# A change to a kernel

A Trainium2 kernel in raw Bass. Each change is traced through the code before it is run; then its result is given, and at the end why.

## The inputs

From the reference program:

~~~python
D_MODEL = 1024
BATCH = 1
SEQ = 512
DEPTH = 1
N_HEADS = 8
QK_NOPE_DIM = 64
QK_ROPE_DIM = 32
V_HEAD_DIM = 64
Q_LORA_RANK = 256
KV_LORA_RANK = 128
ATTN_WIDTH = N_HEADS * V_HEAD_DIM
CONV_WIDTH = 512
CONV_K = 3
N_BRANCH = 2
BRANCH_WIDTH = 512
D_FF = 2816
N_SUB = 3
ROPE_THETA = 10000.0
Q_BLOCK = 128
EPS = 1e-6
IN_COLS = Q_LORA_RANK + KV_LORA_RANK + QK_ROPE_DIM + 3 * CONV_WIDTH + N_BRANCH * D_MODEL
GRID_W = 64
CTX_LEN = 256
D_FOURIER = 256
FOURIER_GROUPS = 4
D_CONV = 256
CONV_WIDTH_2 = 31
N_NA_HEADS = 8
NA_HEAD_DIM = 64
D_NA = N_NA_HEADS * NA_HEAD_DIM
WIN_ROWS = 8
WIN_COLS = 16
QKV_START = D_FOURIER + 2 * D_CONV
KV_START = QKV_START + D_NA
D_IN = QKV_START + 3 * D_NA
D_MIX = D_FOURIER + D_CONV + D_NA
D_FF_2 = 4 * D_MODEL
N_MOD = 6
RMS_EPS = 1e-6
LN_EPS = 1e-5
_drawn_inputs = setup_inputs
def setup_inputs(seed=0):
    out = dict(first_inputs(seed))
    for name, value in second_inputs(seed + 1).items():
        if name != "x":
            out[name + "_2"] = value
    return out
def setup_inputs(seed=0):
    import zlib
    import numpy as np
    out = dict(_drawn_inputs(seed))
    spreads = {}
    factors = {'b_ada': 2.979,
     'q_a_norm': 8.0,
     'kv_a_norm': 8.0,
     'q_norm_nope': 8.0,
     'k_norm_nope': 8.0,
     'q_norm_rope': 8.0,
     'k_norm_rope': 8.0,
     'norm1_g_2': 4.511,
     'conv_dw_b_2': 30.781,
     'conv_norm_g_2': 20.909,
     'conv_norm_b_2': 49.707,
     'conv_pw_b_2': 44.007,
     'na_rpb_2': 8.0,
     'norm2_g_2': 3.664}
    for name, (base, spread) in spreads.items():
        noise = np.random.default_rng([zlib.crc32(name.encode()), seed]).standard_normal(out[name].shape)
        drawn = base * np.exp(spread * noise) if base else spread * noise
        out[name] = __import__('jax').numpy.asarray(drawn.astype(out[name].dtype))
    for name, factor in factors.items():
        out[name] = (out[name] * factor).astype(out[name].dtype)
    return out
~~~

## The kernel

This version passes the check below. Parts that the changes do not touch are left out, as marked.

~~~python
import numpy as np
import concourse.bass as bass
from concourse import mybir
from contextlib import ExitStack, contextmanager
F32 = mybir.dt.float32
F32R = mybir.dt.float32r
I32 = mybir.dt.int32
ALU = mybir.AluOpType
ACT = mybir.ActivationFunctionType
AX = mybir.AxisListType
P = 128
D = 1024
KC = D // P
S = 512
TT = S // P
CTX = 256
FF = 2816
EPS, LN_EPS = 1e-6, 1e-5
H = 8
DN, DR, DV = 64, 32, 64
DQ = DN + DR
QR, KR = 256, 128
CW, CK = 512, 3
COLS, ROWS = 64, 8
WIN = 16
QC = 16
KW = 32
# ... lines 28 to 35 left out
DH = 64
# ... lines 37 to 40 left out
RING = 4
LEAD = 3
STRIP = KC * P
GEM = 256
GEM_RING = 4
# ... lines 46 to 48 left out
U_FFN0 = 0
# ... lines 50 to 52 left out
U_BRANCH = U_GATE + 16
U_OUT = U_BRANCH + KC
U_FFN1 = U_OUT + KC
U_CTX = U_FFN1 + FFN_STRIPS
U_IN2 = U_CTX + 8
U_OUT2 = U_IN2 + 18
U_MLP = U_OUT2 + KC
MLP_PARTS = 4
STRIPS = U_MLP + MLP_PARTS * 2 * KC
V_NORM, V_N1G, V_N2G, V_FIN = 0, 24, 32, 40
V_QA, V_KVA, V_DWB, V_LNG, V_LNB, V_PWB, V_CONV, V_ROWS = 48, 50, 51, 53, 55, 57, 59, 71
# ... lines 64 to 66 left out
class Tally:
    def __init__(self, sem):
        self.sem, self.n, self.it, self.per, self.start = sem, 0, None, 0, 0
    def enter(self, it, per):
        self.it, self.per, self.start = it, per, self.n
    def leave(self, times):
        assert self.n == self.start + self.per, (self.sem, self.n, self.start, self.per)
        self.n, self.it = self.start + self.per * times, None
    def add(self, k=1):
        self.n += k
        return self.n if self.it is None else self.it * self.per + self.n
@contextmanager
def loop(eng, times, *tallies):
    if times == 1:
        yield 0
        return
    with eng.Fori(0, times) as it:
        for t, per in tallies:
            t.enter(it, per)
        yield it
        for t, per in tallies:
            t.leave(times)
def block_pair_kernel(nc, a, out):
    with ExitStack() as ctx:
# ... lines 91 to 101 left out
        H_HI = sb("H_HI", [P, KC * S], F32R)
        H_LO = sb("H_LO", [P, KC * S], F32R)
        place[0] += 64
        A_HI = sb("A_HI", [P, KC * S], F32R)
        A_LO = sb("A_LO", [P, KC * S], F32R)
        RAW = sb("RAW", [P, RING * STRIP])
        W_HI = sb("W_HI", [P, RING * STRIP], F32R)
        W_LO = sb("W_LO", [P, RING * STRIP], F32R)
# ... lines 110 to 114 left out
        IDENT = sb("IDENT", [P, P])
        ONES = sb("ONES", [P, P])
        FLIP = sb("FLIP", [P, P])
        SUM32 = sb("SUM32", [P, 32])
        MOD = sb("MOD", [P, M_COLS])
        AMOD = sb("AMOD", [P, A_COLS])
        GHALF = sb("GHALF", [P, 3 * KC])
        CONST = sb("CONST", [P, 4])
        STAT = sb("STAT", [P, 256])
        FOLDED = sb("FOLDED", [P, M_COLS * 4])
        SQ = sb("SQ", [P, 2 * S])
# ... lines 126 to 129 left out
        RMS = sb("RMS", [P, 2 * TT])
        SG = sb("SG", [P, 2 * S], over=where["SQ"])
        HF = sb("HF", [P, 2 * S], over=where["UN"])
        SSUM = sb("SSUM", [P, S])
# ... lines 134 to 207 left out
        YT = sb("YT", [P, KC * S], over=where["H_HI"])
        YTOK = sb("YTOK", [P, TT * D], over=where["A_HI"])
        bank = [ctx.enter_context(nc.psum_tensor(f"bank{i}", [P, S], F32)) for i in range(8)]
# ... lines 211 to 219 left out
        gem_in = [sem(f"gem_in{i}") for i in range(GEM_RING)]
# ... lines 221 to 236 left out
        std_ready = sem("std_ready")
# ... lines 238 to 240 left out
        nhi_ready = sem("nhi_ready")
        h_ready = sem("h_ready")
        silu_ready = sem("silu_ready")
        ahi_ready = sem("ahi_ready")
        alo_ready = sem("alo_ready")
# ... lines 246 to 276 left out
        mhi_ready = sem("mhi_ready")
        mlo_ready = sem("mlo_ready")
# ... lines 279 to 311 left out
        mix_hi = sem("mix_hi")
        y_ready = sem("y_ready")
        y_turned = sem("y_turned")
        y_scaled = sem("y_scaled")
# ... lines 316 to 322 stand in the diff
            return t.rearrange("p (h d) -> p h d", h=H)
        def soft(n, i):
            return STAT[:, 128 + n % 4 * 3 + i:128 + n % 4 * 3 + i + 1]
        def by_rows(t):
# ... lines 327 to 329 left out
        def window_values(n):
            if n >= 8:
                return chunk(VC, n - 8)
            c, half = n // 2, n % 2
            return VW[:, half * 4 * S:(half + 1) * 4 * S].rearrange("p (t f) -> p t f", t=4)[:, :, c * P:(c + 1) * P]
# ... lines 335 to 337 left out
        def strip_of(t, slot):
            return t[:, slot * STRIP:(slot + 1) * STRIP]
        def rows_of(w):
            return w.rearrange("(k p) n -> p k n", p=P)
        w13 = [rows_of(a["ffn_w13"][0, f]) for f in range(2)]
# ... lines 343 to 345 left out
        w_ada, ada_2 = rows_of(a["w_ada"][0]), rows_of(a["ada_w_2"][0])
        w_in2, w_out2 = rows_of(a["w_in_2"][0]), rows_of(a["w_out_2"][0])
        w_mlp1, w_mlp2 = rows_of(a["mlp_w1_2"][0]), rows_of(a["mlp_w2_2"][0])
        def gem_ffn0(seq):
# ... lines 350 to 356 stand in the diff
        GEM_PLAN = [[(8, gem_ffn0(8), 4, gem_ffn0(16)), (8, gem_ffn0(20), 4, gem_ffn0(28)), (4, gem_ffn0(32), 0, None)],
                    [(8, gem_up1(0), 4, gem_down1(0)), (8, gem_up1(1), 4, gem_down1(1)), (0, None, 0, None)]]
        GEM_AFTER = (0, 2, 4, 6)
        def up_turn(ups, chunks):
            return 2 if not ups else GEM_RING if ups == chunks else chunks
        T_ADA = 9 * D // GEM
        T_2 = T_ADA + 6 * D // GEM
        rpb = nc.dram_tensor("rpb_padded", (2 * WIN + H * RPB_R * RPB_C,), F32, kind="Internal").ap()
        IN2_COLS = [c * P for c in (0, 1, 4, 2, 5, 3)] + [c * P for c in range(6, 18)]
        block = ctx.enter_context(nc.Block())
        @block.sync
        def _(sp):
            def load_strip(u, slot, src):
                dst = strip_of(RAW, slot)[:, 0:src.shape[1] * src.shape[2]]
                sp.wait_ge(lo_ready, u + 1)
                sp.dma_start(dst.rearrange("p (k n) -> p k n", k=src.shape[1]), src).then_inc(raw_in[slot], 16)
            def load_gem(slot, src):
                dst = GBUF[:, slot * KC * GEM:(slot + 1) * KC * GEM].rearrange("p (k n) -> p k n", k=KC)
                sp.dma_start(dst, src).then_inc(gem_in[slot], 16)
            def load_strips(u0, count, src):
                with loop(sp, count // RING) as it:
                    for j in range(RING):
                        load_strip(it * RING + (u0 + j), (u0 + j) % RING, src(it * RING + j))
            def load_gem_after(slot, seq, src):
                sp.wait_ge(gem_done, seq - (GEM_RING - 1))
                load_gem(slot, src)
            def load_ffn(u, f, seq, w13, w2, src):
# ... lines 384 to 395 stand in the diff
                        if downs and m in GEM_AFTER:
                            g = GEM_AFTER.index(m)
                            load_gem_after(g, seq + g, src(tile_down(0, g)))
                    u, seq = u + KC, seq + downs
            def rows(dst, names):
                at = 0
                for name in names:
# ... lines 403 to 405 left out
                    sp.dma_start(dst[at:at + n, :], flat.rearrange("(r p) -> r p", p=P)).then_inc(rows_in, 16)
                    at += n
# ... lines 408 to 411 left out
            with nc.allow_non_contiguous_dma(reason="1024 numbers, 8 to a partition"):
                for i, name in enumerate(("c", "c_2", "c_ctx_2")):
                    v = a[name] if len(a[name].shape) > 1 else a[name].unsqueeze(0)
                    sp.dma_start(CRAW[:, i * KC:(i + 1) * KC], v.rearrange("a (k p) -> p (a k)", p=P)).then_inc(cond_in, 16)
            for t in range(GEM_RING):
                load_gem(t, ada(t))
                if t < 3:
                    sp.dma_start(PBUF[:, t * KC * GEM:(t + 1) * KC * GEM].rearrange("p (k n) -> p k n", k=KC),
                                 ada(5 + t)).then_inc(pe_gem_in[t], 16)
                if t == 1:
                    rows(ROWS1, ["norm_w", "norm1_g_2", "norm2_g_2", "final_norm_g_2", "q_a_norm", "kv_a_norm", "conv_dw_b_2",
                                 "conv_norm_g_2", "conv_norm_b_2", "conv_pw_b_2", "conv_w"])
                    rows(ROWS2, ["b_ada", "ada_b_2"])
# ... lines 425 to 430 stand in the diff
                sp.dma_start(POS[:, :], a["positions"].rearrange("a (t p) -> p (a t)", p=P)).then_inc(head_in, 16)
            sp.dma_start(FREQ[:, :], a["rope_freq"]).then_inc(head_in, 16)
            sp.dma_start(CAUSAL[:, :], a["causal"]).then_inc(head_in, 16)
            flat = a["na_rpb_2"].rearrange("a h r c -> (a h r c)")
            n, pad = H * RPB_R * RPB_C, WIN
            for to, frm, size in ((pad, 0, n), (0, 0, pad), (pad + n, n - pad, pad)):
                sp.dma_start(rpb[to:to + size], flat[frm:frm + size]).then_inc(rpb_in, 16)
            at = 0
            for name, n in (("q_norm_nope", DN), ("k_norm_nope", DN), ("q_norm_rope", DR), ("k_norm_rope", DR)):
                sp.dma_start(HEADW[:, at:at + n], a[name].to_broadcast([P, n])).then_inc(head_in, 16)
                at += n
# ... lines 442 to 444 left out
            for part in (0, 2, 1):
                u = U_CONV + 4 * (0, 2, 1)[part]
                load_strips(u, 4, lambda m: w_in[:, :, i3 + part * CW + m * P:i3 + part * CW + (m + 1) * P])
                if part == 0:
                    sp.wait_ge(strip_done, U_LATENT + RING)
                    sp.dma_start(UQ[:, :].rearrange("p (k n) -> p k n", k=2), rows_of(a["w_uq"][0])).then_inc(up_in, 16)
                    sp.dma_start(UKV[:, :], a["w_ukv"][0]).then_inc(up_in, 16)
# ... lines 452 to 454 left out
            sp.wait_ge(mlo_ready, KC)
# ... lines 456 to 459 left out
            for s, col in enumerate(IN2_COLS):
                load_strip(U_IN2 + s, (U_IN2 + s) % RING, w_in2[:, :, col:col + P])
                if s == 8:
                    sp.wait_ge(strip_done, U_IN2 + 1 + RING)
# ... lines 464 to 466 left out
                    sp.dma_start(DFEAT[:, :], a["dft_feat"]).then_inc(table_in, 16)
                    sp.dma_start(MASK[:, :], a["near"].rearrange("p v k -> p (v k)")).then_inc(table_in, 16)
                    sp.dma_start(WF[:, :].rearrange("p (k n) -> p k n", k=2), rows_of(a["w_fourier_2"][0])).then_inc(table_in, 16)
                    sp.dma_start(PW[:, :].rearrange("p (k n) -> p k n", k=2), rows_of(a["conv_pw_w_2"][0])).then_inc(table_in, 16)
            load_strips(U_OUT2, RING, lambda m: w_out2[:, :, bass.ds(m * P, P)])
            sp.wait_ge(strip_done, U_OUT2 + RING)
            sp.wait_ge(rpb_in, 16 * 3)
            for r in range(ROWS):
                src = bass.AP(rpb.tensor, r * RPB_C, [[1, QC], [RPB_R * RPB_C, H], [1, SPAN_IN]])
                sp.dma_start(RPB[r * QC:(r + 1) * QC, 0:H * SPAN_IN].rearrange("p (h c) -> p h c", h=H), src).then_inc(table_in, 16)
# ... lines 477 to 481 left out
            for t in range(TT):
                sp.wait_ge(ytok_act, t + 1)
                sp.wait_ge(ytok_dve, t + 1)
                sp.dma_start(out[0, t * P:(t + 1) * P, :], YTOK[:, t * D:(t + 1) * D]).then_inc(out_done, 16)
            sp.wait_ge(out_done, 16 * TT)
        @block.gpsimd
        def _(pool):
            pool.memset(IDENT[:, :], 0.0).then_inc(pool_seq, 1)
            pool.memset(ONES[:, :], 1.0).then_inc(const_ready, 1)
            pool.memset(CONST[:, 0:1], EPS).then_inc(const_ready, 1)
            pool.memset(CONST[:, 1:2], LN_EPS).then_inc(const_ready, 1)
            pool.memset(RPB[:, H * SPAN_IN:], 0.0)
            pool.memset(SSUM[:, :], 0.0).then_inc(pool_seq, 1)
# ... lines 495 to 498 left out
            pool.tensor_tensor(SUM32[:, :], IDENT[:, 0:32], IDENT[:, 32:64], ALU.add).then_inc(pool_seq, 1)
            for i in (2, 3):
                pool.wait_ge(pool_seq, i + 1)
                pool.tensor_tensor(SUM32[:, :], SUM32[:, :], IDENT[:, 32 * i:32 * i + 32], ALU.add).then_inc(pool_seq, 1)
# ... lines 503 to 510 left out
            def sum_squares(clear):
                if clear:
                    pool.wait_ge(stat_ready, clear)
                    pool.memset(SSUM[:, :], 0.0).then_inc(pool_seq, 1)
                    seq.add()
                pool.wait_ge(pool_seq, seq.n)
                for k in range(KC - 1):
                    pool.wait_ge(sq_ready, sq.add())
                    pool.tensor_tensor(SSUM[:, :], SSUM[:, :], SQ[:, k % 2 * S:(k % 2 + 1) * S], ALU.add).then_inc(pool_seq, 1)
# ... lines 520 to 530 left out
        def _(pe):
# ... lines 532 to 534 left out
            def products(dst, slot, blocks, hi, lo, n, cols=P, first=True, last=True):
                for i, (b, k) in enumerate(blocks):
                    w_hi = W_HI[:, slot * STRIP + b * cols:slot * STRIP + (b + 1) * cols]
                    w_lo = W_LO[:, slot * STRIP + b * cols:slot * STRIP + (b + 1) * cols]
                    x_hi, x_lo = hi[:, k * n:(k + 1) * n], lo[:, k * n:(k + 1) * n]
                    pe.matmul(dst, w_hi, x_hi, start=first and i == 0, stop=False)
                    pe.matmul(dst, w_hi, x_lo, start=False, stop=False)
                    mm = pe.matmul(dst, w_lo, x_hi, start=False, stop=last and i == len(blocks) - 1)
                return mm
            def strip(u, slot, hi, lo, chunks=KC, n=S, cols=P, each=None):
                wait_strip(u)
                for k in range(chunks):
                    if each is not None:
                        pe.wait_ge(each[0], each[1] + k + 1)
                    mm = products(bank[slot][0:cols, 0:n], slot, [(k, k)], hi, lo, n, cols,
                                  first=k == 0, last=k == chunks - 1)
                mm.then_inc(strip_done, 1)
            def strips(u0, count, hi, lo, chunks=KC, n=S, each=None):
                with loop(pe, count // RING) as it:
                    for j in range(RING):
                        strip(it * RING + (u0 + j), (u0 + j) % RING, hi, lo, chunks, n, each=each if j == 0 else None)
# ... lines 556 to 566 stand in the diff
                first_strips(u0, hi, lo, each)
# ... lines 568 to 582 stand in the diff
                    pe.wait_ge(diag_ready, diag.add())
                    mm = pe.matmul(bank[4][:, t * P:(t + 1) * P], ONES[:, :], DIAG[:, t * P:(t + 1) * P], start=True, stop=True)
                mm.then_inc(rinv_ready, 1)
            def fold(c0, c1, tiles):
                pe.wait_ge(gem_done, tiles)
                for r in range(4):
                    mm = pe.matmul(bank[5][32 * r:32 * r + 32, c0:c1], SUM32[:, :],
# ... lines 590 to 596 stand in the diff
                for i, (_, chunks) in enumerate(FFN_PARTS):
                    if i == 0:
                        new_strips(u, 2 * chunks, H_HI, H_LO, normed())
                    else:
                        strips(u, 2 * chunks, H_HI, H_LO)
                    u += 2 * chunks
                    after_up[i]()
                    strips(u, KC, A_HI, A_LO, chunks, each=widened(chunks))
# ... lines 605 to 635 left out
            def mixer1():
# ... lines 637 to 644 left out
                pe.matmul(bank[5][:, :], ONES[:, :], UN[:, 0:S], start=True, stop=True).then_inc(lat_sum, 1)
# ... lines 646 to 652 left out
                half = H * DQ // 2
# ... lines 654 to 669 left out
                for n in range(2 * H):
                    if n >= 4:
                        pe.wait_ge((turn_act, turn_dve)[n % 2], n // 2 - 1)
                    for t in range(TT):
                        at = (t * H + n // 2) * DQ
# ... lines 675 to 696 left out
                with loop(pe, KC // RING) as it:
                    for j in range(RING):
                        u = it * RING + (U_BRANCH + j)
                        slot = (U_BRANCH + j) % RING
# ... lines 701 to 707 stand in the diff
                for i, b in enumerate((4, 6, 7, 5)):
                    if b == 5:
                        pe.wait_ge(ctx_mod, 1)
                    for k in (2 * i, 2 * i + 1):
                        for t in range(2):
                            mm = pe.transpose(bank[b][:, k % 2 * CTX + t * P:k % 2 * CTX + (t + 1) * P],
                                              CTOK[:, t * D + k * P:t * D + (k + 1) * P], IDENT[:, :])
                    mm.then_inc(ctx_turned, 1)
            def mixer2():
                pe.wait_ge(clo_ready, KC)
                strips(U_CTX, 4, C_HI, C_LO, n=CTX)
                stat()
                strip(U_CTX + 4, U_CTX % RING, C_HI, C_LO, n=CTX)
                spread()
                for j in range(1, 4):
                    strip(U_CTX + 4 + j, (U_CTX + j) % RING, C_HI, C_LO, n=CTX)
                def turn_values(c):
                    for n in (2 * c, 2 * c + 1):
                        if n >= 4:
                            pe.wait_ge((vw_act, vw_dve)[n % 2], n // 2 - 1)
                        for i in range(4):
                            tile = n % 2 * 4 + i
# ... lines 730 to 738 stand in the diff
                pe.wait_ge(table_in, 16 * 6)
                pe.wait_ge(bank_free, U_OUT2 + RING)
                for t in range(TT):
                    for c in range(2):
# ... lines 743 to 760 left out
                def over_tokens(c):
                    for t in range(TT):
                        for i, table in enumerate((TCOS, TSIN)):
                            at = t * S + (2 * c + i) * P
# ... lines 765 to 810 left out
                strips(U_OUT2, KC, A_HI, A_LO)
            def mlp():
                stat()
                spread()
                for part in range(MLP_PARTS):
                    u = U_MLP + 2 * KC * part
                    if part == 0:
# ... lines 818 to 824 stand in the diff
                pe.wait_ge(pe_gem_in[i], 16)
                for k in range(KC):
                    mm = pe.matmul(bank[(6, 7, 5)[i]][0:1, 0:GEM], CSIL[:, C_1 + k:C_1 + k + 1],
                                   PBUF[:, (i * KC + k) * GEM:(i * KC + k + 1) * GEM], start=k == 0, stop=k == KC - 1)
# ... lines 829 to 845 left out
            for b, rows, dst in ((0, ROWS1, V_ROWS), (1, ROWS2, M_CTX), (2, ROWS3, 2 * CK2)):
                pe.transpose(bank[b][:, 0:dst], rows[:, :], IDENT[0:dst, 0:dst]).then_inc(cols_turned, 1)
# ... lines 848 to 850 left out
            for c in range(3 * GEM // P):
                pe.matmul(bank[5][:, 10 + c:11 + c], GROW[0:1, c * P:(c + 1) * P], ONES[0:1, 0:1], start=True, stop=True)
            fold(0, 10, 5)
            ffn(U_FFN0, [lambda: fold(16, 24, 12),
                         nothing, lambda: fold(24, 64, 32)], [nothing] * 3)
            mixer1()
            stat()
            spread()
            ffn(U_FFN1, [lambda: fold(64, M_2, T_ADA),
# ... lines 860 to 876 stand in the diff
                act.wait_ge(raw_in[slot], turn * 16 + 16)
                act.wait_ge(strip_done, u + 1)
                act.activation(strip_of(W_HI, slot), strip_of(RAW, slot), ACT.Copy).then_inc(hi_ready, 1)
            def split_next(u0, it, j):
                u = u0 + j + LEAD
                if not isinstance(it, int) or it * RING + u < STRIPS:
                    split_hi(it * RING + u, u % RING, it + u // RING)
            silu, ahi, un = Tally(silu_ready), Tally(ahi_ready), Tally(un_ready)
# ... lines 885 to 893 stand in the diff
                    act.activation(chunk(H_HI, k), chunk(NRM, k % 4), ACT.Identity,
                                   bias=MOD[:, shift + k:shift + k + 1]).then_inc(nhi_ready, 1)
                    if between is not None and k % 2:
                        between(k // 2)
            def ffn_up(u0, chunks):
                with loop(act, chunks // 2) as it:
                    for p in range(2):
                        split_next(u0, it, 2 * p)
                        split_next(u0, it, 2 * p + 1)
                        g = u0 + 2 * p
# ... lines 904 to 906 left out
                        act.activation(chunk(A_HI, it * 2 + p), HF[:, p * S:(p + 1) * S], ACT.Copy).then_inc(ahi_ready, 1)
            def down(u0, squares):
                if squares:
                    for k in range(KC + 1):
                        if k < KC:
                            split_next(u0, 0, k)
                        if k:
                            act.wait_ge(bank_free, u0 + k + RING)
# ... lines 915 to 920 left out
            def attend(n0, keys, prob, pt, output, meanwhile):
                for n in range(TT * H + 6):
                    if n < TT * H:
# ... lines 924 to 926 left out
                        act.activation(prob[:, n % 4 * S:n % 4 * S + keys(n)], bank[n % 4][:, 0:keys(n)], ACT.Exp,
                                       bias=soft(n, 0), accum_out=soft(n, 1)).then_inc(exp_done, 1)
                    if n == 3:
                        meanwhile()
                    if 0 <= n - 3 < TT * H:
# ... lines 932 to 935 left out
                        act.activation(pt[:, m % 3 * S:m % 3 * S + keys(m)], bank[4 + m % 2][:, 0:keys(m)],
                                       ACT.Copy).then_inc(pt_ready, 1)
# ... lines 938 to 941 left out
            def mixer1():
# ... lines 943 to 953 left out
                act.activation(UN[:, S:2 * S], bank[4][:, :], ACT.Sqrt, bias=CONST[:, 0:1], scale=1.0 / QR).then_inc(lat_std, 1)
                act.activation(RINV[:, :], bank[5][:, :], ACT.Sqrt, bias=CONST[:, 0:1], scale=1.0 / KR).then_inc(lat_std, 1)
# ... lines 956 to 961 left out
                half = H * DQ // 2
                for n in range(3 * TT):
                    act.wait_ge(up_done, n + 1)
                    if n < 2 * TT:
                        act.activation(chunk(QTOK, n, half), bank[4 + n % 4][:, 0:half], ACT.Copy).then_inc(up_read, 1)
                    else:
                        act.activation(heads(chunk(KTOK, n - 2 * TT, H * DQ))[:, :, 0:DN],
                                       bank[4 + n % 4][:, :].rearrange("p (h d) -> p h d", h=H), ACT.Copy).then_inc(up_read, 1)
# ... lines 970 to 972 left out
                with loop(act, TT, (hsum, 1)) as t:
# ... lines 974 to 976 left out
                    for j in range(RING):
# ... lines 978 to 981 left out
                        if j == 0:
                            act.wait_ge(head_sum, hsum.add())
                            act.activation(STAT[:, 0:2 * H], STAT[:, 0:2 * H], ACT.Sqrt, bias=CONST[:, 0:1],
                                           scale=1.0 / DN).then_inc(head_std, 1)
                            act.activation(STAT[:, 2 * H:3 * H + 1], STAT[:, 2 * H:3 * H + 1], ACT.Sqrt, bias=CONST[:, 0:1],
                                           scale=1.0 / DR).then_inc(head_std, 1)
                for n in range(0, 2 * H, 2):
                    act.wait_ge(turned, n + 1)
                    act.activation(chunk(QT, n // 2), bank[4 + n % 4][0:DQ, :], ACT.Copy).then_inc(turn_act, 1)
                def values():
                    for n in range(2 * H, 2 * H + TT, 2):
                        act.wait_ge(turned, n + 1)
                        act.activation(chunk(V, n - 2 * H), bank[4 + n % 4][:, :], ACT.Copy).then_inc(turn_act, 1)
                attend(0, lambda n: (n % TT + 1) * P, PROB, PT,
                       lambda c, src: act.activation(chunk(A_HI, c), src, ACT.Copy), values)
                with loop(act, KC // RING) as it:
                    for j in range(RING):
                        split_next(U_BRANCH, it, j)
                        act.wait_ge(merged, it * RING + (j + 1))
                        act.activation(chunk(H_HI, it * RING + j), UN[:, j % 2 * S:(j % 2 + 1) * S], ACT.Copy).then_inc(mhi_ready, 1)
                down(U_OUT, 2 * (KC - 1))
            def mixer2():
                act.wait_ge(gem_done, T_2)
                def context_strip(s):
# ... lines 1006 to 1008 left out
                    act.activation(dst, bank[(U_CTX + s) % RING][:, 0:CTX], ACT.Copy).then_inc(bank_free, 1)
# ... lines 1010 to 1014 left out
                def turned_values(n):
                    act.wait_ge(vw_turned, n + 1)
                    act.activation(window_values(n), window_bank(n), ACT.Copy).then_inc(vw_act, 1)
                for s in range(len(IN2_COLS)):
# ... lines 1019 to 1021 left out
                    if s in (2, 4):
                        act.wait_ge(strip_done, u + 1 + RING)
                        p = s // 2 - 1
                        act.activation(SQ[:, p * S:(p + 1) * S], src[:, :], ACT.Sigmoid).then_inc(sig_ready, 1)
# ... lines 1026 to 1028 left out
                    if s >= 6:
                        act.wait_ge(strip_done, u + 1 + RING)
                        part, c = (s - 6) // 4, (s - 6) % 4
# ... lines 1032 to 1048 left out
                for t in (0, 2):
                    act.wait_ge(uc_done, t + 1)
                    act.activation(chunk(UC, t), bank[t][:, :], ACT.Copy).then_inc(uc_act, 1)
# ... lines 1052 to 1057 left out
                act.activation(chunk(FT, 0), bank[0][:, :], ACT.Copy).then_inc(ft_act, 1)
                act.wait_ge(ln_sum, 2)
                act.activation(bank[4][:, :], bank[4][:, :], ACT.Sqrt, bias=CONST[:, 1:2], scale=1.0 / CW2).then_inc(ln_std, 1)
                for c in range(2):
                    act.wait_ge(z_ready, c + 1)
                    act.activation(chunk(ACC, c), chunk(ACC, c), ACT.Silu, bias=COL1[:, V_LNB + c:V_LNB + c + 1],
                                   scale=COL1[:, V_LNG + c:V_LNG + c + 1]).then_inc(act_ready, 1)
                def outputs():
                    for i, m in enumerate((2, 3, 0, 1)):
# ... lines 1067 to 1069 left out
                        else:
                            ins = act.activation(chunk(A_HI, m), bank[4 + i][:, :], ACT.Identity,
                                                 bias=COL1[:, V_PWB + m - 2:V_PWB + m - 1])
# ... lines 1073 to 1076 left out
            def mlp():
                token_rms()
                norm(M_2 + 3 * KC)
                for part in range(MLP_PARTS):
                    u = U_MLP + 2 * KC * part
                    with loop(act, KC // RING) as it:
                        for j in range(RING):
# ... lines 1084 to 1088 left out
                            act.activation(chunk(A_HI, it * RING + j), HF[:, j % 2 * S:(j % 2 + 1) * S],
                                           ACT.Copy).then_inc(ahi_ready, 1)
# ... lines 1091 to 1093 left out
            for k in range(KC):
                act.wait_ge(x_turned, k + 1)
                act.activation(chunk(X, k), bank[k % RING][:, :], ACT.Copy).then_inc(x_ready, 1)
# ... lines 1097 to 1101 left out
            for i, (dst, b) in enumerate(((COL1[:, 0:V_ROWS], 0), (COL2[:, :], 1), (COL3[:, :], 2))):
                act.wait_ge(cols_turned, i + 1)
                act.activation(dst, bank[b][:, 0:dst.shape[1]], ACT.Copy).then_inc(cols_ready, 1)
            act.sem_inc(bank_free, RING)
            for i in range(3):
                act.wait_ge(pe_gem_done, i + 1)
                act.activation(GROW[:, i * GEM:(i + 1) * GEM], bank[(6, 7, 5)[i]][0:1, 0:GEM], ACT.Copy).then_inc(grow_ready, 1)
            for u in range(LEAD):
                act.wait_ge(raw_in[u], 16)
                act.activation(strip_of(W_HI, u), strip_of(RAW, u), ACT.Copy).then_inc(hi_ready, 1)
# ... lines 1112 to 1122 left out
            for i, (_, chunks) in enumerate(FFN_PARTS):
                ffn_up(u, chunks)
                u += 2 * chunks
                if i == 1:
                    act.wait_ge(ctx_in, 16)
                    for t in range(2):
                        act.activation(SQ[:, :], CTOK[:, t * D:(t + 1) * D], ACT.Square,
                                       accum_out=STAT[:, 200 + t:201 + t]).then_inc(ctx_sq, 1)
                        act.wait_ge(ctx_sq, t + 1)
                    act.activation(STAT[:, 200:202], STAT[:, 200:202], ACT.Sqrt, bias=CONST[:, 0:1],
                                   scale=1.0 / D).then_inc(ctx_std, 1)
                down(u, 3 * (KC - 1) if i == 2 else 0)
                u += KC
                if i == 1:
                    for k in range(KC):
                        act.wait_ge(ctx_full, k + 1)
# ... lines 1139 to 1149 stand in the diff
            seq = Tally(dve_seq)
            def after(ins):
                ins.then_inc(dve_seq, 1)
                dve.wait_ge(dve_seq, seq.add())
            def split_lo(u, slot):
                dve.wait_ge(hi_ready, u + 1)
                dve.tensor_tensor(strip_of(W_LO, slot), strip_of(RAW, slot), strip_of(W_HI, slot).bitcast(F32),
                                  ALU.subtract).then_inc(lo_ready, 1)
            def split_next(u0, it, j, per=RING):
                u = u0 + j + LEAD
                if not isinstance(it, int) or it * per + u < STRIPS:
                    split_lo(it * per + u, u % RING)
            silu, ahi, nhi, std = Tally(silu_ready), Tally(ahi_ready), Tally(nhi_ready), Tally(std_ready)
# ... lines 1163 to 1185 left out
            def gem_step(slot, seq_no, vec, at, also=None):
                dve.wait_ge(gem_in[slot], gem_of[slot].add(16))
                if not isinstance(seq_no, int) or seq_no:
                    dve.wait_ge(gem_done, seq_no)
                if also is not None:
                    after(gem_tile(slot, also, at + (T_2 - T_ADA)))
                gem_tile(slot, vec, at).then_inc(gem_done, 1)
# ... lines 1193 to 1202 left out
            def token_factors():
                dve.wait_ge(std_ready, std.add())
# ... lines 1205 to 1208 left out
            def norm(factor, shift, between=None):
                dve.wait_ge(rinv_ready, rinv.add())
                start = h_own.n
                def normed(k):
                    if k >= 4:
                        dve.wait_ge(h_ready, start + k - 3)
                    dve.scalar_tensor_tensor(out=chunk(NRM, k % 4), in0=chunk(X, k), scalar=AMOD[:, factor + k:factor + k + 1],
                                             in1=bank[4][:, :], op0=ALU.mult, op1=ALU.mult).then_inc(un_ready, 1)
                normed(0)
                normed(1)
                for k in range(KC):
                    dve.wait_ge(nhi_ready, nhi.add())
                    dve.scalar_tensor_tensor(out=chunk(H_LO, k), in0=chunk(NRM, k % 4), scalar=MOD[:, shift + k:shift + k + 1],
                                             in1=chunk(H_HI, k).bitcast(F32), op0=ALU.add, op1=ALU.subtract).then_inc(h_ready, 1)
                    h_own.add()
                    if k + 2 < KC:
                        normed(k + 2)
                    if between is not None and k % 2:
                        between(k // 2)
            def ffn_up(u0, chunks, ups, seq_no, vec, tile, also):
                gem, per = [], up_turn(ups, chunks)
                if ups:
                    gem = [(t, 16) for t in gem_of] + [(seq, 4 * gem_seq + (2 * (gem_seq + 1) if also is not None else 0))]
                with loop(dve, chunks // per, (silu, per), (ahi, per), (alo_own, per), *gem) as it:
# ... lines 1233 to 1250 stand in the diff
                        split_next(u0, it, j)
                        dve.wait_ge(strip_done, it * RING + (u0 + j + 1 + RING))
                        dve.scalar_tensor_tensor(out=chunk(X, it * RING + j), in0=bank[(u0 + j) % RING][:, :],
                                                 scalar=gate[:, bass.ds(it * RING + (gate0 + j), 1)],
                                                 in1=chunk(X, it * RING + j), op0=ALU.mult, op1=ALU.add).then_inc(bank_free, 1)
                        if u0 + KC == STRIPS:
                            dve.wait_ge(bank_free, u0 + j + 1 + RING)
                            dve.tensor_scalar(chunk(YT, j), chunk(X, j), COL1[:, V_FIN + j:V_FIN + j + 1], None,
                                              ALU.mult).then_inc(y_ready, 1)
                        if j in gem_at:
                            g = gem_at.index(j)
                            gem_step(g, seq_no + g, vec, tile(0, g))
# ... lines 1263 to 1267 left out
            def ffn(u, f, seq_no, vec, gate0, also, after_up, after_down):
                for part, (_, chunks) in enumerate(FFN_PARTS):
# ... lines 1270 to 1272 left out
                    u, seq_no = u + 2 * chunks, seq_no + ups
                    down(u, GHALF, gate0, seq_no, vec, tile_down, GEM_AFTER if downs else ())
                    after_down[part]()
                    u, seq_no = u + KC, seq_no + downs
# ... lines 1277 to 1428 left out
            def mixer2():
# ... lines 1430 to 1481 left out
                def biases(heads):
                    for h in heads:
                        dve.wait_ge(rpb_turned, h + 1)
                        span = bank[BIAS_BANKS[h % 3]][:, 0:SPAN]
                        for v in range(3):
                            first = WIN - v * WIN // 2
# ... lines 1488 to 1499 left out
                def outputs():
                    for i, m in enumerate((2, 3, 0, 1)):
                        dve.wait_ge(mix_hi, i + 1)
                        lo, hi = chunk(A_LO, m), chunk(A_HI, m).bitcast(F32)
# ... lines 1504 to 1517 left out
            def mlp():
                token_factors()
                norm(A_2 + KC, M_2 + 3 * KC)
                for part in range(MLP_PARTS):
                    u = U_MLP + 2 * KC * part
                    with loop(dve, KC // RING, (silu, RING), (ahi, RING), (alo_own, RING)) as it:
                        for j in range(RING):
                            hf = HF[:, j % 2 * S:(j % 2 + 1) * S]
                            split_next(u, it, j)
                            dve.wait_ge(alo_ready, alo_own.add(0))
# ... lines 1528 to 1532 left out
                            dve.tensor_tensor(chunk(A_LO, it * RING + j), hf, chunk(A_HI, it * RING + j).bitcast(F32),
                                              ALU.subtract).then_inc(alo_ready, 1)
# ... lines 1535 to 1574 left out
            dve.sem_inc(h_ready, 2)
            dve.sem_inc(alo_ready, 2)
# ... lines 1577 to 1585 left out
            for u in range(LEAD):
                split_lo(u, u)
            norm(A_1, 0)
            ffn(U_FFN0, 0, 8, C_1, 0, None, [first_gate, nothing, mixer_modulation], [nothing] * 3)
# ... lines 1590 to 1592 left out
            ffn(U_FFN1, 1, T_ADA, C_2, 2 * KC, C_CTX, [last_gate, context_rms, second_modulation], [nothing, context, nothing])
            mixer2()
            mlp()
            dve.wait_ge(std_ready, std.add())
# ... lines 1597 to 1604 stand in the diff
        "ctx_2", "c_ctx_2", "ada_w_2", "ada_b_2", "norm1_g_2", "norm2_g_2", "w_in_2", "w_fourier_2", "conv_dw_w_2",
        "conv_dw_b_2", "conv_norm_g_2", "conv_norm_b_2", "conv_pw_w_2", "conv_pw_b_2", "na_rpb_2", "w_out_2",
        "mlp_w1_2", "mlp_w2_2", "final_norm_g_2"]
def constants():
    f = 1.0 / np.float32(10000) ** (np.arange(0, DR, 2, dtype=np.float32) / np.float32(DR))
    feat = np.arange(DH)
    turn = 2 * np.pi * np.outer(feat, feat) / DH
    two = np.kron(np.eye(2), np.cos(turn)), np.kron(np.eye(2), np.sin(turn))
    tok = np.arange(S)
    turn = 2 * np.pi * (np.outer(tok, tok) % S) / S
    scale = 1.0 / np.sqrt(S * DH)
    q, k = np.arange(P)[:, None], np.arange(P)[None, :]
    near = np.zeros((P, 3, KW), np.float32)
    for v, (tile, w) in enumerate(((0, 0), (1, 8), (3, 32))):
        col, key = QC * tile + np.arange(P)[:, None] % QC, w + np.arange(KW)[None, :]
        first = np.clip(col - WIN // 2, 0, COLS - WIN)
# ... lines 1621 to 1641 left out
~~~

## The check

Each version is built for the chip and then run in the instruction-level simulator with its race detector on. The run must end, and the outputs must be finite and agree with the reference within bounds. A version can fail by a data race, a semaphore race, a deadlock, NaN or inf, wrong values, a read of memory that it has not written, or a refusal by the build. The simulator fills memory that was never written with NaN and refuses most reads of bytes that still belong to an earlier tile. The race detector takes semaphore waits and drains, with what follows from them, as order. Queue order serves between TensorE's matmuls and transposes, except in the row-tile case below; on another engine it does not order a compute instruction's write after an earlier compute instruction's read, whatever the distance. It also counts as data races, when nothing orders them, two engines on one PSUM bank and 32-partition quadrant, reads included; two matmuls from different row tiles of one tiling mode into one bank and quadrant; and two Pool instructions in which different Q7 cores both read or both write the same 16 partitions, the cores being counted from each operand's start partition. A wait on an engine's compute instruction covers its earlier compute instructions. Most reads of SBUF or PSUM bytes last written under another tensor's name are refused, padding included.

## Change 1, to the kernel above

~~~diff
--- before.py
+++ after.py
@@ -316,7 +316,6 @@
         ytok_act = sem("ytok_act")
         ytok_dve = sem("ytok_dve")
         out_done = sem("out_done")
-        OUT_BANKS = (0, 1, 2, 3, 5, 6, 7, 0)
         def chunk(t, k, n=S):
             return t[:, bass.ds(k * n, n)]
         def heads(t):
@@ -350,7 +349,7 @@
             return lambda it, g: it * GEM_RING + (seq + g)
         def gem_up1(part):
             def tile(it, g):
-                return it * 2 + (T_ADA + g // 2 + (8 + 8 * part if g % 2 else 4 * part))
+                return it * 2 + (T_ADA + g // 2 + (4 * part if g % 2 else 8 + 8 * part))
             return tile
         def gem_down1(part):
             return lambda it, g: T_ADA + 12 + 8 * part + g
@@ -384,12 +383,20 @@
                 for part, (c0, chunks) in enumerate(FFN_PARTS):
                     ups, tile_up, downs, tile_down = GEM_PLAN[f][part]
                     per = up_turn(ups, chunks)
-                    with loop(sp, chunks // per) as it:
+                    def turn(it, first=0):
                         for j in range(2 * per):
                             col = (it * per + (j // 2 + c0)) * P + (j % 2) * FF
-                            load_strip(it * 2 * per + (u + j), (u + j) % RING, w13[:, :, bass.ds(col, P)])
+                            if j >= first:
+                                load_strip(it * 2 * per + (u + j), (u + j) % RING, w13[:, :, bass.ds(col, P)])
                             if ups and j % 2 and j // 2 < GEM_RING:
                                 load_gem_after(j // 2, it * GEM_RING + (seq + j // 2), src(tile_up(it, j // 2)))
+                    if u == U_FFN0:
+                        turn(0, LEAD)
+                        for it in range(1, chunks // per):
+                            turn(it)
+                    else:
+                        with loop(sp, chunks // per) as it:
+                            turn(it)
                     u, seq = u + 2 * chunks, seq + ups
                     for m in range(KC):
                         load_strip(u + m, (u + m) % RING, w2[:, c0:c0 + chunks, m * P:(m + 1) * P])
@@ -425,6 +432,8 @@
                     rows(ROWS3, ["conv_dw_w_2"])
                     for i in range(TT):
                         sp.dma_start(XTOK[:, i * D:(i + 1) * D], a["x"][0, i * P:(i + 1) * P, :]).then_inc(x_in, 16)
+            for j in range(LEAD):
+                load_strip(U_FFN0 + j, j, w13[0][:, :, j // 2 * P + j % 2 * FF:j // 2 * P + j % 2 * FF + P])
             load_gem_after(0, GEM_RING, ada(GEM_RING))
             load_ffn(U_FFN0, 0, 8, w13[0], w2[0], ada)
             with nc.allow_non_contiguous_dma(reason="512 positions, one to a partition"):
@@ -556,11 +565,16 @@
             def first_strips(u0, hi, lo, each):
                 for j in range(LEAD):
                     wait_strip(u0 + j)
+                slots = [(u0 + j) % RING for j in range(LEAD)]
                 for k in range(KC):
+                    at = [slice(s * STRIP + k * P, s * STRIP + (k + 1) * P) for s in slots]
                     pe.wait_ge(each[0], each[1] + k + 1)
-                    for j in range(LEAD):
-                        slot = (u0 + j) % RING
-                        mm = products(bank[slot][:, :], slot, [(k, k)], hi, lo, S, first=k == 0, last=k == KC - 1)
+                    for s, cut in zip(slots, at):
+                        pe.matmul(bank[s][:, :], W_HI[:, cut], chunk(hi, k), start=k == 0, stop=False)
+                        pe.matmul(bank[s][:, :], W_LO[:, cut], chunk(hi, k), start=False, stop=False)
+                    pe.wait_ge(each[2], each[3] + k + 1)
+                    for s, cut in zip(slots, at):
+                        mm = pe.matmul(bank[s][:, :], W_HI[:, cut], chunk(lo, k), start=False, stop=k == KC - 1)
                         if k == KC - 1:
                             mm.then_inc(strip_done, 1)
             def new_strips(u0, count, hi, lo, each):
@@ -568,15 +582,16 @@
                 strip(u0 + LEAD, (u0 + LEAD) % RING, hi, lo)
                 strips(u0 + RING, count - RING, hi, lo)
             sq, sq_last, diag = Tally(sq_used), Tally(sq_ready), Tally(diag_ready)
-            h, alo = Tally(h_ready), Tally(alo_ready)
+            h, nhi, alo = Tally(h_ready), Tally(nhi_ready), Tally(alo_ready)
             h.n = alo.n = 2
             pe.sem_inc(strip_done, RING)
-            def stat():
+            def stat(b=4):
                 pe.wait_ge(sq_used, sq.add(KC - 1))
+                for t in range(TT):
+                    pe.matmul(bank[b][:, t:t + 1], SSUM[:, t * P:(t + 1) * P], ONES[:, 0:1], start=t == 0, stop=False)
                 pe.wait_ge(sq_ready, sq_last.add(KC))
                 for t in range(TT):
-                    pe.matmul(bank[4][:, t:t + 1], SSUM[:, t * P:(t + 1) * P], ONES[:, 0:1], start=True, stop=False)
-                    mm = pe.matmul(bank[4][:, t:t + 1], SQ[:, S + t * P:S + (t + 1) * P], ONES[:, 0:1], start=False, stop=True)
+                    mm = pe.matmul(bank[b][:, t:t + 1], SQ[:, S + t * P:S + (t + 1) * P], ONES[:, 0:1], start=False, stop=t == TT - 1)
                 mm.then_inc(stat_ready, 1)
             def spread():
                 for t in range(TT):
@@ -590,7 +605,7 @@
                                    FOLDED[:, 4 * c0 + r:4 * c1:4], start=True, stop=True)
                 mm.then_inc(mod_summed, 1)
             def normed():
-                return h_ready, h.add(KC) - KC
+                return nhi_ready, nhi.add(KC) - KC, h_ready, h.add(KC) - KC
             def widened(chunks):
                 return alo_ready, alo.add(chunks) - chunks
             def ffn(u, after_up, after_down):
@@ -701,7 +716,7 @@
                         wait_strip(u)
                         products(bank[slot][:, :], slot, [(k, k) for k in range(4)], A_HI, A_LO, S)
                         products(bank[4 + slot][:, :], slot, [(k, k) for k in range(4, KC)], A_HI, A_LO, S).then_inc(strip_done, 1)
-                new_strips(U_OUT, KC, H_HI, H_LO, (mlo_ready, 0))
+                new_strips(U_OUT, KC, H_HI, H_LO, (mhi_ready, 0, mlo_ready, 0))
             def context():
                 fold(M_CTX, M_COLS, T_2)
                 pe.wait_ge(ctx_ready, 2)
@@ -730,9 +745,9 @@
                             mm = pe.transpose(bank[4 + n % 4][:, i * P:(i + 1) * P],
                                               VT[:, (c % 2 * 8 + tile) * P:(c % 2 * 8 + tile + 1) * P], IDENT[:, :])
                         mm.then_inc(vw_turned, 1)
-                first_strips(U_IN2, H_HI, H_LO, normed())
-                for s in range(LEAD, len(IN2_COLS)):
-                    strip(U_IN2 + s, (U_IN2 + s) % RING, H_HI, H_LO)
+                each = normed()[2:]
+                for s in range(len(IN2_COLS)):
+                    strip(U_IN2 + s, (U_IN2 + s) % RING, H_HI, H_LO, each=each if s == 0 else None)
                     if s >= 15:
                         pe.wait_ge(bank_free, U_IN2 + s + RING)
                         turn_values(s - 15)
@@ -818,7 +833,24 @@
                         new_strips(u, KC, H_HI, H_LO, normed())
                     else:
                         strips(u, KC, H_HI, H_LO)
-                    strips(u + KC, KC, A_HI, A_LO, each=widened(KC))
+                    if part < MLP_PARTS - 1:
+                        strips(u + KC, KC, A_HI, A_LO, each=widened(KC))
+                        continue
+                    strips(u + KC, RING, A_HI, A_LO, each=widened(KC))
+                    for j in range(RING, KC):
+                        strip(u + KC + j, (u + j) % RING, A_HI, A_LO)
+                        if j == 5:
+                            turn_back(0)
+            def turn_back(half):
+                for t in range(TT):
+                    if t == TT - 1 and half:
+                        pe.wait_ge(std_ready, 6)
+                    for k in range(4 * half, 4 * half + 4):
+                        if t == 0:
+                            pe.wait_ge(y_ready, k + 1)
+                        mm = pe.transpose(bank[4 - 4 * half + t][:, k % 4 * P:(k % 4 + 1) * P],
+                                          YT[:, k * S + t * P:k * S + (t + 1) * P], IDENT[:, :])
+                    mm.then_inc(y_turned, 1)
             def nothing():
                 pass
             def modulate(i):
@@ -860,17 +892,8 @@
                          nothing, lambda: fold(M_2, M_CTX, T_2)], [nothing, context, nothing])
             mixer2()
             mlp()
-            stat()
-            for n in range(2 * TT):
-                t, half = n // 2, n % 2
-                if n == 7:
-                    pe.wait_ge(ytok_act, 1)
-                for k in range(4 * half, 4 * half + 4):
-                    if t == 0:
-                        pe.wait_ge(y_ready, k + 1)
-                    mm = pe.transpose(bank[OUT_BANKS[n]][:, k % 4 * P:(k % 4 + 1) * P],
-                                      YT[:, k * S + t * P:k * S + (t + 1) * P], IDENT[:, :])
-                mm.then_inc(y_turned, 1)
+            stat(TT - 1)
+            turn_back(1)
         @block.scalar
         def _(act):
             def split_hi(u, slot, turn):
@@ -885,9 +908,9 @@
             std, nhi, hsum = Tally(stat_ready), Tally(nhi_ready), Tally(head_sum)
             def square(k, j):
                 act.activation(SQ[:, j * S:(j + 1) * S], chunk(X, k), ACT.Square).then_inc(sq_ready, 1)
-            def token_rms():
+            def token_rms(b=4):
                 act.wait_ge(stat_ready, std.add())
-                act.activation(RMS[:, 0:TT], bank[4][:, 0:TT], ACT.Sqrt, bias=CONST[:, 0:1], scale=1.0 / D).then_inc(std_ready, 1)
+                act.activation(RMS[:, 0:TT], bank[b][:, 0:TT], ACT.Sqrt, bias=CONST[:, 0:1], scale=1.0 / D).then_inc(std_ready, 1)
             def norm(shift, between=None):
                 for k in range(KC):
                     act.wait_ge(un_ready, un.add())
@@ -1139,11 +1162,11 @@
                         act.activation(chunk(C_HI, k, CTX), chunk(HF, k % 4, CTX), ACT.Copy).then_inc(chi_ready, 1)
             mixer2()
             mlp()
-            token_rms()
+            token_rms(TT - 1)
             act.wait_ge(y_scaled, 1)
             for t in range(TT):
-                act.wait_ge(y_turned, 2 * t + 1)
-                act.activation(YTOK[:, t * D:t * D + S], bank[OUT_BANKS[2 * t]][:, :], ACT.Copy,
+                act.wait_ge(y_turned, t + 1)
+                act.activation(YTOK[:, t * D:t * D + S], bank[4 + t][:, :], ACT.Copy,
                                scale=RMS[:, TT + t:TT + t + 1]).then_inc(ytok_act, 1)
         @block.vector
         def _(dve):
@@ -1233,18 +1256,18 @@
                     for c in range(per):
                         p, g = c % 2, u0 + 2 * c
                         split_next(u0, it, 2 * c, 2 * per)
+                        split_next(u0, it, 2 * c + 1, 2 * per)
                         dve.wait_ge(alo_ready, alo_own.add(0) - 1)
                         alo_own.add()
                         dve.wait_ge(silu_ready, silu.add())
                         dve.wait_ge(strip_done, it * 2 * per + (g + 2 + RING))
                         dve.tensor_tensor(HF[:, p * S:(p + 1) * S], SG[:, p * S:(p + 1) * S], bank[(g + 1) % RING][:, :],
                                           ALU.mult).then_inc(bank_free, 2)
-                        split_next(u0, it, 2 * c + 1, 2 * per)
                         dve.wait_ge(ahi_ready, ahi.add())
                         dve.tensor_tensor(chunk(A_LO, it * per + c), HF[:, p * S:(p + 1) * S],
                                           chunk(A_HI, it * per + c).bitcast(F32), ALU.subtract).then_inc(alo_ready, 1)
                         if ups and c < GEM_RING:
-                            gem_step(c, it * GEM_RING + (seq_no + c), vec, tile(it, c), also if c % 2 == 0 else None)
+                            gem_step(c, it * GEM_RING + (seq_no + c), vec, tile(it, c), also if c % 2 else None)
             def down(u0, gate, gate0, seq_no=0, vec=None, tile=None, gem_at=()):
                 def turn(it, strips):
                     for j in strips:
@@ -1597,8 +1620,8 @@
             after(dve.reciprocal(RMS[:, TT:], RMS[:, 0:TT]))
             dve.sem_inc(y_scaled, 1)
             for t in range(TT):
-                dve.wait_ge(y_turned, 2 * t + 2)
-                dve.tensor_scalar(YTOK[:, t * D + S:(t + 1) * D], bank[OUT_BANKS[2 * t + 1]][:, :], RMS[:, TT + t:TT + t + 1],
+                dve.wait_ge(y_turned, TT + t + 1)
+                dve.tensor_scalar(YTOK[:, t * D + S:(t + 1) * D], bank[t][:, :], RMS[:, TT + t:TT + t + 1],
                                   None, ALU.mult).then_inc(ytok_dve, 1)
 _INS = ["x", "c", "positions", "w_ada", "b_ada", "norm_w", "ffn_w13", "ffn_w2", "w_in", "q_a_norm", "w_uq", "kv_a_norm",
         "w_ukv", "q_norm_nope", "k_norm_nope", "q_norm_rope", "k_norm_rope", "conv_w", "w_branch", "w_out", "c_2",
~~~

### Trace

1. The diff, in order.
 - `OUT_BANKS` goes.
 - `gem_up1`: the odd and even tile formulas swap.
 - `load_ffn`: the first part of FFN0 is unrolled and skips strips 0..2. Those are now loaded before `load_gem_after(0, GEM_RING, ...)` (RAW slots 0..2, `lo_ready`, `raw_in`).
 - `first_strips`: hi products wait on one semaphore, lo products on another; banks of three slots.
 - `stat(b)`: SSUM products come before the `sq_ready` wait, with one start per bank. `normed()` returns four values.
 - U_OUT passes `mhi_ready`; mixer2 uses plain `strip` calls.
 - `mlp`: the last down is split, and `turn_back(0)` runs after strip j=5 into banks 4..7. The tail runs `stat(3)` and `turn_back(1)` into banks 0..3. ScalarE and VectorE follow on `y_turned`.
 - VectorE `ffn_up`: the second `split_next` moves earlier, and `also` goes to odd c.

2. Gem tiles. For part 0 (8 tiles, two turns of four), old g=0,2 gave T_ADA+0..3 and carried `also`. Now g=1,3 give the same tiles, and `also if c % 2` follows them. Part 1 gives offsets 4..7 on odd g. Both SP and VectorE take the tile from the plan. The `seq` tally reserves `2 * (gem_seq + 1)` for two `also` steps a turn, and c=1,3 are still two. The counts agree.

3. Early strips. Are strips loaded twice or missed? `load_strip(U_FFN0 + j, j, ...)` uses columns 0, FF, P for j=0,1,2, equal to `(j // 2 + c0) * P + (j % 2) * FF` with c0=0. `turn(0, LEAD)` starts loading at j=3 but still performs the gem load at j=1 (slot 0, sequence 8, waiting `gem_done` 5). That load follows sequence 4, as before. Later turns are integers, and `u == U_FFN0` holds only for the first part of f=0, since U_FFN1 is larger.

4. Could the early loads hang? They wait `lo_ready` 1..3, while the first `split_lo` needs those very loads, so a seed must exist. The passing code also waited `lo_ready` 1 for strip 0, but only after gem 4 was issued. If VectorE seeded it after gem step 4, there would be a cycle. The seed lies in lines left out, beside `dve.sem_inc(h_ready, 2)` or elsewhere; this stays a small doubt. Any aliasing of RAW with startup buffers is left out too.

5. `first_strips`. Trip k=0: wait `nhi_ready` base+1, then W_HI and W_LO times H_HI into three banks, start on the first. Next wait `h_ready` base+1, then W_HI times H_LO. ScalarE's H_HI write itself carries `.then_inc(nhi_ready, 1)`, and the H_LO write carries `h_ready`. Each bank holds one group, so interleaving three banks clears no other group's bits. At k=7 each bank's last matmul stops and increments `strip_done`. `nhi` starts at 0 as VectorE's does, while `h.n` keeps its seed of 2; each normalisation adds 8 to both. For U_OUT, `mhi_ready` follows `chunk(H_HI, ...)` writes from 0.

6. Does any caller hand the 4-tuple to `strip`, which reads only `each[0]`, `each[1]`? FFN and MLP go to `new_strips`. Mixer2 takes `normed()[2:]`, that is `h_ready` and its base, so strip 0 waits for all eight H_LO chunks and the rest follow in queue order. The latent call in mixer1 is left out; three 128-wide strips there fit `first_strips`, but the line is not visible.

7. `stat`. SSUM at t=0 starts and clears the bank's bits in all four quadrants; t=1..3 have start False on clear bits and overwrite columns 1..3. The SQ matmuls then add. The Trainium skill's PSUM page gives this as a sound idiom for disjoint columns. SSUM was already guarded by `sq_used`; only SQ chunk 7 needs the `sq_ready` wait, which still precedes it. Pool's clear waits `stat_ready`, after both reads. Earlier readers of bank 4 lie behind `h_ready`, merge, context or `attend` waits that the PE queue passed long before.

8. `turn_back(0)`. After strip j=5 it waits `y_ready` 1..4, which VectorE posts after strips 0..3: no cycle. It writes banks 4..7 while strips use 0..3. Bank 4's last readers are the MLP's `normed` products, whose results PE awaited through `h_ready`. Banks 5..7 were last read for mixer2's outputs, before the A_HI and A_LO operands of U_OUT2. Each `t` increments `y_turned`: 1..4.

9. YTOK lies over A_HI, and strips j=6,7 read A_HI after `y_turned` is already 4. Can ScalarE overwrite it? It first runs `token_rms(TT - 1)`, waiting on `stat_ready` from the final PE `stat`, after strips 6 and 7. VectorE waits `std_ready`, which follows that. No early write.

10. `stat(3)`. With latent strips counted as four (416 columns), U_MLP is 2 mod 4, so the last down uses slots 2,3,0,1,2,3,0,1 and bank 3 belongs to j=5. `sq_used` 7 means chunks 0..6 were squared, and the square of chunk 5 waited `bank_free` for strip 5's read. VectorE reading strip 7 meanwhile is in bank 1.

11. `turn_back(1)`. At t=0, k=4 waits only `y_ready` 5, yet bank 0 held strip 6. The hazard closes through `stat`: its `sq_ready` wait covers chunk 7's square, behind `bank_free` for strip 7. At t=3, `pe.wait_ge(std_ready, 6)` must cover ScalarE's read of bank 3. Root computations: two FFNs, mixer1, mixer2, MLP, final, so six, and the sixth is that read. VectorE waits 5..8 on banks 0..3, ScalarE 1..4 on banks 4..7. Half 0 holds features 0..511 and goes to `t * D`, half 1 to `t * D + S`.

12. `ffn_up`. Moved `split_next(2c+1)` writes the W_LO slot of strip g = u0+2c. Is PE done with it? `split_lo` waits `hi_ready`, and ScalarE's `split_hi` waited `strip_done` for that strip. ScalarE does both splits before the Silu, so it does not wait on this VectorE trip. PE's strip g+1 needs banks freed on earlier trips only. RAW for g+4 needs at most gem c+1, whose SP wait is `gem_done` seq+c-2, already met. No cycle.

13. Weighing. No fault is established. The riskiest new access is the transpose into bank 3 after the final root, closed by `pe.wait_ge(std_ready, 6)`; the overlap of YTOK with live A_HI is closed by `stat_ready`. The open doubts are the unseen seed of `lo_ready` and the unseen latent call. The forecast is a pass.

Verdict before the run: it passes the check (chance of passing: 80 in 100).

### Result

The version passed the check.

## Why change 1 passed

A near version deadlocked:

~~~text
DeadlockException: Deadlock detected!
simulate(): machine quiescent with 6 timeline(s) still parked — deadlock:
  Core 0: DVE waits for SP, SP waits for DVE.
  The program has branches, so an instruction said to be still to come may never run.
  Core 0: DVE is stuck at I-10305 (RegisterAlu, just before kernel.py:1195): gem_in0 (Sem110) is 32 and must be >= 48. SP I-202 (DMACopy, kernel.py:374) would add 16, but comes 1 instruction after I-200, where SP is stuck; 8 more instructions would add to it.
[cut]
~~~

From that version to this one:

~~~diff
--- before.py
+++ after.py
@@ -385,7 +385,8 @@
                     per = up_turn(ups, chunks)
                     def turn(it, first=0):
-                        for j in range(first, 2 * per):
+                        for j in range(2 * per):
                             col = (it * per + (j // 2 + c0)) * P + (j % 2) * FF
-                            load_strip(it * 2 * per + (u + j), (u + j) % RING, w13[:, :, bass.ds(col, P)])
+                            if j >= first:
+                                load_strip(it * 2 * per + (u + j), (u + j) % RING, w13[:, :, bass.ds(col, P)])
                             if ups and j % 2 and j // 2 < GEM_RING:
                                 load_gem_after(j // 2, it * GEM_RING + (seq + j // 2), src(tile_up(it, j // 2)))
~~~

The easiest break is in `turn(0, LEAD)`. It must skip three strip loads that were issued earlier, yet keep the gem load that shares the j loop. In the passing version j runs over `range(2 * per)`, and `if j >= first` guards only `load_strip`. At j=1 `load_gem_after(0, 8, ...)` therefore still runs. It waits for `gem_done` 5 and supplies the third load of slot 0, after sequences 0 and 4, which takes `gem_in[0]` to 48.

The near version had `for j in range(first, 2 * per)` with first = 3, so j=1 and its gem load vanished. Its message agrees: DVE is stuck with `gem_in0` at 32, needing 48. SP's next slot 0 load, I-202, likely sequence 12 of the second turn, lies behind I-200, where SP waits for DVE. The message does not print what I-200 waits on. That gem load's own wait would be `gem_done` 9, which DVE can only reach by finishing sequence 8, and the strip waits on `lo_ready` before it also need DVE to move on.

The rule comes from the code: VectorE waits for 16 more on `gem_in[slot]` per gem step, so every step needs its load issued without depending on that step. The near run's message shows the cycle.

On a chip. No chip run of this version is shown, and a pass in the simulator leaves that open.

The trace in hindsight. The forecast was right. Step 3 decided it: it saw that `turn(0, LEAD)` "still performs the gem load at j=1 (slot 0, sequence 8, waiting `gem_done` 5)", the load whose absence stopped the near version. It did not spell out the 48 that VectorE waits for. Steps 4 and 6 rested on left-out lines, the seed of `lo_ready` and the latent call, and step 10 on an assumed count of four latent strips; step 8's last readers of banks 5..7 are partly left out as well. The run settles that neither the early loads nor the latent call hangs or races in the simulator.

To carry over. When the first iterations of a loop are hoisted, list every load in the loop body and skip only the hoisted one. Here, counting `gem_in[slot]` per slot against the consumer's waits shows a lost load at once.
